# A change to a kernel

A Trainium2 kernel in Tile for eight cores. Each change is traced through the code before it is run; then its result is given, and at the end why.

## The inputs

From the reference program:

~~~python
D_MODEL = 1024
BATCH = 1
SEQ = 256
DEPTH = 2
N_MIXERS = 2
N_SELF_HEADS = 12
N_MEM_HEADS = 4
HEAD_DIM = 64
SELF_WIDTH = N_SELF_HEADS * HEAD_DIM
MEM_WIDTH = N_MEM_HEADS * HEAD_DIM
MIX_WIDTH = SELF_WIDTH + MEM_WIDTH
N_MEM = 256
D_FF = -(-8 * D_MODEL // (3 * 256)) * 256
FOX_Q_BLOCK = 128
MOBA_BLOCK = 256
MOBA_TOPK = 3
MOBA_Q_CHUNK = 32
N_FOX_LAYERS = (DEPTH + 1) // 2
N_MOBA_LAYERS = DEPTH // 2
FOX_PROJ = 3 * SELF_WIDTH + N_SELF_HEADS + MEM_WIDTH
MOBA_PROJ = 3 * SELF_WIDTH + MEM_WIDTH
NEG = -1e30
RMS_EPS = 1e-6
kernel_name = "hybrid_fox_moba_memory_trunk"
_drawn_inputs = setup_float32
def setup_float32(seed: int = 0) -> dict:
    key = jax.random.key(0)
    ks = jax.random.split(key, 14)
    f32 = jnp.float32
    x = jax.random.normal(ks[0], (BATCH, SEQ, D_MODEL), f32)
    mem = jax.random.normal(ks[1], (BATCH, N_MEM, D_MODEL), f32)
    norm_mix = 1.0 + 0.02 * jax.random.normal(ks[2], (DEPTH, D_MODEL), f32)
    norm_mem = 1.0 + 0.02 * jax.random.normal(ks[3], (DEPTH, D_MODEL), f32)
    norm_ffn = 1.0 + 0.02 * jax.random.normal(ks[4], (DEPTH, D_MODEL), f32)
    norm_final = 1.0 + 0.02 * jax.random.normal(ks[5], (D_MODEL,), f32)
    w_in_fox = jax.random.normal(ks[6], (N_FOX_LAYERS, D_MODEL, FOX_PROJ), f32) * D_MODEL ** -0.5
    b_fgate = jax.random.uniform(ks[7], (N_FOX_LAYERS, N_SELF_HEADS), f32, 1.0, 4.0)
    w_in_moba = jax.random.normal(ks[8], (N_MOBA_LAYERS, D_MODEL, MOBA_PROJ), f32) * D_MODEL ** -0.5
    w_mem_kv = jax.random.normal(ks[9], (DEPTH, D_MODEL, 2 * MEM_WIDTH), f32) * D_MODEL ** -0.5
    w_out = jax.random.normal(ks[10], (DEPTH, MIX_WIDTH, D_MODEL), f32) * MIX_WIDTH ** -0.5
    w_gate_up = jax.random.normal(ks[11], (DEPTH, D_MODEL, 2 * D_FF), f32) * D_MODEL ** -0.5
    w_down = jax.random.normal(ks[12], (DEPTH, D_FF, D_MODEL), f32) * D_FF ** -0.5
    return {"x": x, "mem": mem, "norm_mix": norm_mix, "norm_mem": norm_mem,
            "norm_ffn": norm_ffn, "norm_final": norm_final, "w_in_fox": w_in_fox,
            "b_fgate": b_fgate, "w_in_moba": w_in_moba, "w_mem_kv": w_mem_kv,
            "w_out": w_out, "w_gate_up": w_gate_up, "w_down": w_down}
def setup_float32(seed=0):
    import zlib
    import numpy as np
    out = dict(_drawn_inputs(seed))
    spreads = {}
    factors = {'norm_mix': 3.76, 'norm_mem': 8.0, 'norm_ffn': 2.828, 'norm_final': 2.701}
    for name, (base, spread) in spreads.items():
        noise = np.random.default_rng([zlib.crc32(name.encode()), seed]).standard_normal(out[name].shape)
        drawn = base * np.exp(spread * noise) if base else spread * noise
        out[name] = __import__('jax').numpy.asarray(drawn.astype(out[name].dtype))
    for name, factor in factors.items():
        out[name] = (out[name] * factor).astype(out[name].dtype)
    return out
def setup_inputs():
    return {k: jnp.asarray(v).astype(jnp.bfloat16) for k, v in setup_float32(0).items()}
~~~

## The kernel

This version passes the check below. Parts that the changes do not touch are left out, as marked.

~~~python
import numpy as np
from contextlib import ExitStack
from concourse import mybir, bass
GROUPS = [list(range(8))]
BF = mybir.dt.bfloat16
HF = mybir.dt.float16
F32 = mybir.dt.float32
A = mybir.AluOpType
AF = mybir.ActivationFunctionType
AX = mybir.AxisListType
ET = mybir.EngineType
FF = 352
# ... lines 13 to 43 left out
        self.name, self.eng, self.dur, self.fn = name, eng, dur, fn
        self.dep_names, self.alloc, self.free, self.xfer = list(deps), len(alloc), len(free), xfer
class Planner:
    def __init__(self, banks, tune, gates):
        self.ops, self.by, self.banks, self.tune, self.gates = [], {}, banks, tune, gates
    def op(self, name, eng, dur, fn, deps=(), alloc=(), free=(), xfer=None):
# ... lines 50 to 69 left out
    def plan(self):
# ... lines 71 to 80 left out
        while live:
# ... lines 82 to 109 left out
            for _ in range(o.alloc):
                bank_t.remove(min(bank_t))
            for _ in range(o.free):
                bank_t.append(o.end + 0.1)
            live.remove(o)
            if o.eng == "SP":
                sp_seq.pop(0)
            order.append(o)
            for u in o.users:
                u.left -= 1
                u.ready = max(u.ready, o.avail if o.xfer else o.end + _lat(o.eng, u.eng))
                if not u.left:
                    live.append(u)
# ... lines 123 to 175 stand in the diff
    out = outs[0][0]
    pid = nc.sync.partition_id()
    self_core = pid < 6
    pid_a = nc.scalar.partition_id()
    mem_core = pid_a > 5
    mem_sel = (pid + 2) >> 3
    ctab = nc.inline_tensor(_core_table(), name="core_table")
# ... lines 183 to 185 left out
    with ExitStack() as st:
# ... lines 187 to 190 left out
        wpp = st.enter_context(tc.psum_pool(name="warm", bufs=1))
        def ps(name, dtype=F32):
            return pp.tile([128, 512 if dtype == F32 else 1024], dtype, name=name, tag="ps")
        def W(name, shape, dtype=BF):
            return wp.tile(shape, dtype, name=name)
        def T(name, shape, dtype=F32):
            return tp.tile(shape, dtype, name=name)
# ... lines 198 to 208 left out
        st.enter_context(tc.manual_schedule(engines={ET.PE, ET.Activation, ET.DVE, ET.Pool, ET.SP}))
        def bcast(dst, src, **kw):
            s = sems.pop(0)
            inc = cc.remote_dma_broadcast_einops(dst, src, remote_sem=s, **kw)
            cc.wait_inc(s, inc, acquire=[dst])
# ... lines 214 to 217 left out
        kv_sb = W("kv_sb", [128, 2, 1024])
        gr = W("gr", [32, 128])
        ct = W("ct", [128, 4], F32)
        bfg = W("bfg", [128, 2])
        gfin = W("gfin", [128, 128])
        xc = W("xc", [128, 2, 128])
        wf = W("wf", [128, 8, 2])
        wq = [W(f"wq{l}", [128, 8, 128]) for l in range(2)]
        wk = [W(f"wk{l}", [128, 8, 128]) for l in range(2)]
        wv = [W(f"wv{l}", [128, 8, 128]) for l in range(2)]
        wo = [W(f"wo{l}", [128, 8, 128]) for l in range(2)]
        wg = [W(f"wg{l}", [128, 8, FF]) for l in range(2)]
        wu = [W(f"wu{l}", [128, 8, FF]) for l in range(2)]
# ... lines 231 to 234 left out
        ld = nc.sync.dma_start
        def rows2(a):
            return a.rearrange("(t p) d -> p t d", p=128)
        def wsrc(a, off, n, k0=0, kn=8):
# ... lines 239 to 246 left out
        def reads(tile, inst):
            for i in first_reader[tile.name]:
                dep(inst, i, "either load")
# ... lines 250 to 259 left out
        def load_gu(l, w, off, k0, kn):
            return [ld(out=w[l][:, k0:k0 + kn, :], in_=wsrc(ins["w_gate_up"][l], pid * FF + off, FF, k0, kn))]
        def load_d(l, part):
            if part < 2:
                return [ld(out=wda[l][:, part, :], in_=ins["w_down"][l, 128 * part:128 * part + 128, :])]
            return [ld(out=wdb[l][:], in_=ins["w_down"][l, 256:352, :])]
# ... lines 266 to 268 left out
        P = Planner(7, TUNE, GATES)
        V = {}
        P0 = P.op
        def load(name, fn, dur, deps=()):
            P0(name, "SP", 0.45, fn, deps=deps, xfer=(1.0, dur, 0.9))
        def bc(name, fn, dep_, dur=0.73):
            P0(name, "POOL", 0.06, fn, deps=[dep_], xfer=(0.42, dur, 0.35))
        identb = W("identb", [128, 128])
# ... lines 277 to 282 stand in the diff
        vpad = per("vpad", [128, 2, 192])
        vmem = [ap.tile([128, 2, 192], HF, name=f"vmem{t}") for t in range(2)]
        act = per("act", [128, 384])
        warm_ps = wpp.tile([128, 512], F32, name="warm_ps")
        gT = W("gT", [128, 32], F32)
        gkv = W("gkv", [128, 8], F32)
        nl0 = ap.tile([128, 2, 2], HF, name="nl0")
        nl1 = ap.tile([128, 2], HF, name="nl1")
        def warm(n):
            for _ in range(n):
                nc.tensor.matmul(warm_ps[:], lhsT=wsrc_t[:, 0:128], rhs=wsrc_t[:], start=True, stop=True)
        nc.vector.memset(gr[:], 0.0)
        nc.vector.memset(wsrc_t[:], 0.0)
        nc.gpsimd.memset(identb[:], 0.0)
        nc.gpsimd.affine_select(out=identb[:], in_=identb[:], compare_op=A.not_equal, fill=1.0,
                                base=0, pattern=[[-1, 128]], channel_multiplier=1)
# ... lines 299 to 304 stand in the diff
        nc.gpsimd.memset(M[:], 0.0)
        nc.gpsimd.affine_select(out=M[:], in_=M[:], compare_op=A.is_ge, fill=-1e30, base=0,
                                pattern=[[-1, 256]], channel_multiplier=1)
        P0("consts", "POOL", 3.6, lambda: None)
        def zero_pads():
            for t in range(2):
                nc.gpsimd.memset(vpad[0][t][:], 0.0)
            for t in range(2):
                for l in range(2):
                    nc.gpsimd.memset(act[l][t][:, FF:], 0.0)
# ... lines 315 to 317 left out
        P0("pid", "SP", 0.0, lambda: None)
        for t in range(2):
            load(f"x{t}", lambda t=t: ld(out=x_sb[:, t, :], in_=ins["x"][0, 128 * t:128 * t + 128, :]), 0.78)
        P0("pid_load", "SP", 0.95, lambda: None)
# ... lines 322 to 326 left out
        def small():
# ... lines 328 to 341 left out
        INST = {}
        def gload(name, fn, dur):
            def go():
                for i in fn():
                    dep(i, INST[GATES[name]], "after that step's instruction")
            load(name, go, dur)
        def m_(ssq, scale, eps, name):
            V[name + "_m"] = T(name + "_m", [128, 1])
            nc.vector.tensor_scalar(V[name + "_m"][:], V[ssq][:], scale / 1024, V[eps][:] if isinstance(eps, str) else eps,
                                    op0=A.mult, op1=A.add)
        def pow_(name):
            V[name] = ap.tile([128, 1], F32, name=name)
            nc.gpsimd.tensor_tensor(V[name][:], V[name + "_m"][:], neghalf[:], op=A.pow)
        def inv_sqrt(name, ssq, scale, eps, deps):
            P0(name + "_m", "DVE", 0.1, lambda: m_(ssq, scale, eps, name), deps=deps)
            P0(name, "POOL", 0.51, lambda: pow_(name), deps=[name + "_m"])
        xT = ap.tile([128, 8, 256], HF, name="xT")
        kvT = ap.tile([128, 8, 256], HF, name="kvT")
        memT = ap.tile([128, 8, 256], HF, name="memT")
        def square(name, src, t, eng):
            junk = T("junk", [128, 1024], BF)
            V[name] = ap.tile([128, 1], F32, name=name)
            if eng == "ACT":
                i = nc.scalar.activation(junk[:], src[:, t, :], AF.Square, accum_out=V[name][:])
            else:
# ... lines 367 to 411 stand in the diff
        def fps_f():
            V["fps"] = ps("fps")
            for t in range(2):
                for k in range(8):
                    nc.tensor.matmul(V["fps"][:, 2 * t:2 * t + 2], lhsT=xT[:, k, 128 * t:128 * t + 128], rhs=wf[:, k, :],
                                     start=(k == 0), stop=(k == 7))
        P0("fps", "PE", 0.4, fps_f, deps=XG + ["wf"], alloc=[1])
        def z_f():
            V["z"] = T("z", [128, 2, 2])
            nc.vector.tensor_tensor(V["z"][:], V["fps"][:, 0:4].rearrange("p (t h) -> p t h", t=2),
                                    bfg[:].unsqueeze(1).to_broadcast([128, 2, 2]), op=A.add)
        P0("z", "DVE", 0.08, z_f, deps=["fps", "bfg"], free=[1])
        def ln_f():
            az = T("az", [128, 2, 2])
            nc.scalar.activation(az[:], V["z"][:], AF.Abs)
            e = T("e", [128, 2, 2])
            nc.scalar.activation(e[:], az[:], AF.Exp, scale=-1.0)
# ... lines 429 to 431 left out
        def nl_f():
            nl = T("nl", [128, 2, 2])
# ... lines 434 to 436 left out
        sc, sc2, epss, epss4, xs = [], [], [], [], []
# ... lines 438 to 447 left out
        def ds_f(t):
            nc.vector.tensor_scalar(ds[t][:], identh[:], V[f"s{t}"][:], None, op0=A.mult)
        def xs_f(t):
            V[f"xs{t}"] = c = ap.tile([128, 128], HF, name=f"xs{t}")
            nc.gpsimd.tensor_scalar(c[:], xc[:, t, :], V[f"s{t}"][:], None, op0=A.mult)
        for t in range(2):
            inv_sqrt(f"s{t}", f"xssq{t}", 1.0, 1.0, [f"xsq{t}"])
            P0(f"scales{t}", "POOL", 0.9, lambda t=t: scales(t), deps=[f"s{t}"])
            P0(f"ds{t}", "DVE", 0.13, lambda t=t: ds_f(t), deps=[f"s{t}"])
            P0(f"xs{t}", "POOL", 0.58, lambda t=t: xs_f(t), deps=[f"s{t}", "xc"])
        def v3(p):
            return p.rearrange("p (h d) -> p h d", h=2)
        Q = [ap.tile([128, 256], HF, name=f"Q{l}") for l in range(2)]
        K = [ap.tile([128, 256], HF, name=f"K{l}") for l in range(2)]
        kmem = ap.tile([128, 256], HF, name="kmem")
        def wide(name, w, src):
            V[name] = p = ps(name)
            for k in range(8):
# ... lines 466 to 474 stand in the diff
            for t in range(2):
                for k in range(8):
                    i = nc.tensor.matmul(p[:, 128 * t:128 * t + 128], lhsT=src[:, k, 128 * t:128 * t + 128], rhs=w[:, k, :],
# ... lines 478 to 484 stand in the diff
        P0("v0", "DVE", 0.4, v0_f, deps=["vps", "zero_pads"], free=[1])
# ... lines 486 to 492 stand in the diff
                   deps=[f"mT{t}{part}"], free=[1])
        MG = [f"mG{t}{p}" for t in range(2) for p in "ab"]
        def bias(l, t):
            S = V[f"S{l}{t}"] = [ps(f"S{t}{h}") for h in range(2)]
            for h in range(2):
                s = S[h]
                def decay(j, cols, **kw):
                    src = nl0[:, j, h:h + 1] if l == 0 else nl1[:, h:h + 1]
                    nc.tensor.matmul(s[:, cols], lhsT=src.to_broadcast([128, 128]),
                                     rhs=U[:, 0:cols.stop - cols.start], **kw)
                if t == 0:
                    nc.tensor.matmul(s[:, 0:256], lhsT=identb[:], rhs=M[:], start=True, stop=False)
                    decay(0, slice(0, 128), start=False, stop=False)
                else:
                    decay(0, slice(0, 256), start=True, stop=False)
                    decay(1, slice(128, 256), start=False, stop=False)
                    nc.tensor.matmul(s[:, 128:256], lhsT=identb[:], rhs=M[:, 0:128], start=False, stop=False)
        def scores(l, t):
            S = V[f"S{l}{t}"]
            ts = slice(128 * t, 128 * t + 128)
            for h in range(2):
                hs = slice(64 * h, 64 * h + 64)
                if l == 1 and t == 0:
                    nc.tensor.matmul(S[h][:, 128:256], lhsT=Q[l][hs, ts], rhs=kmem[hs, 128:256], start=False, stop=False)
                    nc.tensor.matmul(S[h][:, 0:128], lhsT=Q[l][hs, ts], rhs=K[l][hs, 0:128], start=False, stop=True)
                else:
# ... lines 519 to 526 stand in the diff
            def ex(h):
# ... lines 528 to 534 stand in the diff
                nc.vector.reciprocal(rc[:], V["sm" + n][:])
                V["rc" + n] = T("rcx", [128, 2, 64], HF)
                nc.vector.tensor_copy(V["rc" + n][:], rc[:].unsqueeze(2).to_broadcast([128, 2, 64]))
            def tr(h):
                V[f"pt{n}{h}"] = ps("pT", HF)
                for b in range(2):
                    nc.tensor.transpose(V[f"pt{n}{h}"][:, 128 * b:128 * b + 128], V[f"pr{n}{h}"][:, 128 * b:128 * b + 128], identh[:])
            def cp(h):
                V[f"pts{n}{h}"] = T("pts", [128, 256], HF)
                (nc.vector.tensor_copy if h == 0 else nc.scalar.copy)(V[f"pts{n}{h}"][:], V[f"pt{n}{h}"][:, 0:256])
            def rb():
                V["rb" + n] = ps("rb")
                nc.tensor.matmul(V["rb" + n][:, 0:128], lhsT=V["rc" + n][:].rearrange("p h d -> p (h d)"),
                                 rhs=ds[t][:], start=True, stop=True)
            def rbs():
                V["rbs" + n] = T("rbs", [128, 128], HF)
# ... lines 551 to 563 left out
            for h in range(2):
# ... lines 565 to 568 left out
                P0(f"pv{n}{h}", "PE", 0.14, lambda h=h: pv(h), deps=[f"cp{n}{h}"] + vdeps + ([f"pv{n}0"] if h else []),
                   alloc=[1] if h == 0 else [])
            P0("rd" + n, "DVE", 0.28, rd, deps=[f"ex{n}0", f"ex{n}1"])
            P0("rb" + n, "PE", 0.07, rb, deps=["rd" + n, f"ds{t}"], alloc=[1])
            P0("rbs" + n, "DVE", 0.2, rbs, deps=["rb" + n], free=[1])
            P0("hpay" + n, "DVE", 0.2, ev, deps=[f"pv{n}1", "rbs" + n], free=[1])
            bc("hd" + n, lambda: bcast(hd_all[l][t][:], V["hpay" + n][:], repeat="R (a k) t -> S (R a) k t", sizes=dict(k=8)), "hpay" + n)
        def ssq_share(key, src, dep_, sall, sname):
            def sq():
                V["sq" + key] = T("sq", [128, 128], BF)
                nc.scalar.activation(V["sq" + key][:], V[src][:, 0:128], AF.Square)
            def mm():
                V["sqp" + key] = ps("sqps")
                nc.tensor.matmul(V["sqp" + key][:, 0:1], lhsT=V["sq" + key][:], rhs=onesb[:], start=True, stop=True)
            def cpy():
                V["sp" + key] = T("sp", [128, 1])
                INST["sp" + key] = nc.vector.tensor_copy(V["sp" + key][:], V["sqp" + key][:, 0:1])
            P0("sq" + key, "ACT", 0.2, sq, deps=[src, dep_])
            P0("sqp" + key, "PE", 0.03, mm, deps=["sq" + key], alloc=[1])
            P0("sp" + key, "DVE", 0.07, cpy, deps=["sqp" + key], free=[1])
# ... lines 589 to 598 stand in the diff
                nc.scalar.copy(V[name + "_hi"][:], V[src][:, 0:128])
            def lo():
                V[name + "_lo"] = ap.tile([128, 128], HF, name=name + "_lo")
                nc.vector.tensor_tensor(V[name + "_lo"][:], V[src][:, 0:128], V[name + "_hi"][:], op=A.subtract)
            P0(name + "_hi", "ACT", 0.16, hi, deps=dep_)
            P0(name, "DVE", 0.2, lo, deps=[name + "_hi"], free=[1])
        def carry(p, name, **kw):
            nc.tensor.matmul(p[:, 0:128], lhsT=identh[:], rhs=V[name + "_hi"][:], start=True, stop=False)
            nc.tensor.matmul(p[:, 0:128], lhsT=identh[:], rhs=V[name + "_lo"][:], start=False, stop=False)
        def attn_out(l, t):
            n = f"{l}{t}"
            def mm():
                V["wo" + n] = p = ps("wops")
                if l == 0:
                    nc.tensor.matmul(p[:, 0:128], lhsT=V[f"xs{t}"][:], rhs=identh[:], start=True, stop=False)
                else:
                    carry(p, f"h2{t}")
                for k in range(8):
                    nc.tensor.matmul(p[:, 0:128], lhsT=wo[l][:, k, :], rhs=hd_all[l][t][:, k, :], start=False, stop=(k == 7))
# ... lines 618 to 625 stand in the diff
            ssq_total("rh" + n, "s1a" + n, s1_all[l][t], 4.0, f"epssq{t}")
        def ffn(l, t):
            n = f"{l}{t}"
            def c_f():
                V["c" + n] = T("c", [128, 1])
                nc.vector.tensor_scalar(V["c" + n][:], V["rh" + n][:], V["rh" + n][:], V[f"sdbl{t}"][:], op0=A.mult, op1=A.mult)
            def gu(nm, w, c0, c1, o):
                if o == 0:
                    V[nm + n] = ps(nm)
                for k in range(8):
                    nc.tensor.matmul(V[nm + n][:, o:o + c1 - c0], lhsT=h1_all[l][t][:, k, :], rhs=w[l][:, k, c0:c1], start=(k == 0), stop=(k == 7))
            def th(i, src, w):
                V[f"th{n}{i}"] = T(f"th{i}", [128, w])
                INST[f"th{i}{n}"] = nc.scalar.activation(V[f"th{n}{i}"][:], V[src + n][:, 0:w], AF.Tanh, scale=V["rh" + n][:])
            def sg(i, src, w):
                V[f"sg{n}{i}"] = T(f"sg{i}", [128, w])
# ... lines 642 to 650 left out
            def cp(i):
                w = (256, 128)[i]
                V[f"aT{n}{i}"] = T(f"aT{i}", [128, w], HF)
                INST[f"aT{i}{n}"] = nc.vector.tensor_copy(V[f"aT{n}{i}"][:], V[f"aTp{n}{i}"][:, 0:w])
            def down(b, js):
                if "part" + n not in V:
                    V["part" + n] = ap.tile([128, 8, 128], HF, name="part" + n)
                ws = [(wda[l][:, 0, :], 128), (wda[l][:, 1, :], 128), (wdb[l][:, :], 96)]
                if 0 in js:
                    V[f"dp{n}{b}"] = ps("dps")
                for j in js:
                    w, m = ws[j]
                    nc.tensor.matmul(V[f"dp{n}{b}"][:], lhsT=V[f"aT{n}{j // 2}"][0:m, 128 * (j % 2):128 * (j % 2) + 128],
                                     rhs=w[0:m, 512 * b:512 * b + 512], start=(j == 0), stop=(j == 2))
            def dcp(b):
                INST[f"part{n}{b}"] = (nc.scalar.copy if b == 0 else nc.vector.tensor_copy)(
# ... lines 667 to 675 stand in the diff
            P0("th1" + n, "ACT", 0.23, lambda: th(1, "gu", 96), deps=["gu" + n, "rh" + n])
            P0("sg1" + n, "DVE", 0.17, lambda: sg(1, "gu", 96), deps=["th1" + n])
            P0("ac1" + n, "DVE", 0.24, lambda: ac(1, "gu", 128, 96), deps=["sg1" + n, "c" + n, "zero_pads"], free=[1])
            P0("aTp0" + n, "PE", 0.14, lambda: tr(0), deps=["ac0" + n], alloc=[1])
            P0("aT0" + n, "DVE", 0.2, lambda: cp(0), deps=["aTp0" + n], free=[1])
# ... lines 681 to 689 stand in the diff
        def sum0(t):
            n = f"0{t}"
            def mm():
                V[f"sum{t}"] = p = ps("sps")
                carry(p, "h1" + n)
                for k in range(8):
                    nc.tensor.matmul(p[:, 0:128], lhsT=pd_all[0][t][:, k, :], rhs=identh[:], start=False, stop=(k == 7))
            def pay():
# ... lines 698 to 704 stand in the diff
            ssq_total(f"r2{t}", f"s2a{t}", s2_all[0][t], 1.0, f"epss{t}")
        def proj1(t):
            aT = h2_all[0][t]
            ts = slice(128 * t, 128 * t + 128)
            def mm(j, w):
                V[f"p1{j}{t}"] = p = ps("p1" + j)
                for k in range(8):
                    nc.tensor.matmul(p[:, 0:128], lhsT=aT[:, k, :], rhs=w[:, k, :], start=(k == 0), stop=(k == 7))
            def scale(j):
                V[f"{j}s{t}"] = T(j + "s", [128, 128], HF)
                nc.scalar.activation(V[f"{j}s{t}"][:], V[f"p1{j}{t}"][:, 0:128], AF.Copy, scale=V[f"r2{t}"][:])
            def rs():
                V[f"rs{t}"] = T("rs", [128, 1])
                nc.vector.tensor_scalar(V[f"rs{t}"][:], V[f"r2{t}"][:], ct[:, 0:1], None, op0=A.mult)
# ... lines 719 to 722 left out
                V[f"{j}T{t}"] = ps(j + "T", HF)
# ... lines 724 to 733 left out
            P0(f"K1{t}", "DVE", 0.27, lambda: nc.vector.scalar_tensor_tensor(K[1][:, ts], V[f"kT{t}"][:, 0:128], ct[:, 0:1], kmem[:, ts],
                                                                          op0=A.mult, op1=A.add), deps=[f"kT{t}", "km"], free=[1])
        def final(t):
            n = f"1{t}"
            def mm():
                V[f"y{t}"] = p = ps("yps")
                nc.tensor.matmul(p[:, 0:128], lhsT=V["h1" + n + "_hi"][:], rhs=identh[:], start=True, stop=False)
                nc.tensor.matmul(p[:, 0:128], lhsT=V["h1" + n + "_lo"][:], rhs=identh[:], start=False, stop=False)
                for k in range(8):
                    nc.tensor.matmul(p[:, 0:128], lhsT=identh[:], rhs=pd_all[1][t][:, k, :], start=False, stop=(k == 7))
            def pay():
                V[f"payf{t}"] = T("pay", [128, 128], HF)
                nc.vector.tensor_tensor(V[f"payf{t}"][:], V[f"y{t}"][:, 0:128], gfin[:], op=A.mult)
            def sq():
                junk = T("junk2", [128, 128], BF)
                V[f"spf{t}"] = T("sp", [128, 1])
                nc.scalar.activation(junk[:], V[f"y{t}"][:, 0:128], AF.Square, accum_out=V[f"spf{t}"][:])
            def out_():
# ... lines 752 to 767 stand in the diff
        gload("wo1", lambda: load_o(1), 0.77)
        gload("gfin", lambda: [ld(out=gfin[:], in_=ins["norm_final"][:].unsqueeze(0).to_broadcast([128, 128]))], 0.18)
        gload("wg1a", lambda: load_gu(1, wg, 0, 0, 4), 1.1)
        gload("wg1b", lambda: load_gu(1, wg, 0, 4, 4), 1.1)
        gload("wu1a", lambda: load_gu(1, wu, 2816, 0, 4), 1.1)
        gload("wu1b", lambda: load_gu(1, wu, 2816, 4, 4), 1.1)
        for p_, d in enumerate((0.76, 0.79, 0.6)):
            gload("wd1" + "abc"[p_], lambda p_=p_: load_d(1, p_), d)
        BD = ["nl", "M", "consts"]
        attention(0, 0, ["Q0", "K0"], BD, ["v0"])
        attention(0, 1, ["Q0", "K0"], BD, ["v0"])
        attn_out(0, 0)
# ... lines 780 to 788 stand in the diff
        P0("vm", "DVE", 0.55, vm_f, deps=["vmps", "zero_pads"], free=[1])
        sum0(0)
        sum0(1)
        proj1(0)
        attention(1, 0, ["Q10", "K10"], ["p1k0"], ["v10", "vm"])
        proj1(1)
        attention(1, 1, ["Q11", "K11", "K10"], ["p1k1"], ["v10", "v11"])
        def tanh_set():
            nc.scalar.preload_act_table_set("exp_and_others")
        P0("tanh_set", "ACT", 1.3, tanh_set, deps=["ex001", "ex011", "hpay01"])
# ... lines 799 to 801 left out
        ffn(1, 1)
        final(0)
        final(1)
        order = P.plan()
        pe = 2.6
        for o in order:
# ... lines 808 to 813 stand in the diff
~~~

## The check

Each version is built for the chip and then run in the instruction-level simulator with its race detector on. The run must end, and the outputs must be finite and agree with the reference within bounds. A version can fail by a data race, a semaphore race, a deadlock, NaN or inf, wrong values, a read of memory that it has not written, or a refusal by the build. The simulator fills memory that was never written with NaN and refuses most reads of bytes that still belong to an earlier tile. Tile gives a tile its slot at its first write; tiles of one tag take their slots in the order in which the code first writes them, while other ready work may be reordered; a deadlock over slots is found when the kernel is built. The race detector takes semaphore waits and drains, with what follows from them, as order. Queue order serves between TensorE's matmuls and transposes, except in the row-tile case below; on another engine it does not order a compute instruction's write after an earlier compute instruction's read, whatever the distance. It also counts as data races, when nothing orders them, two engines on one PSUM bank and 32-partition quadrant, reads included; two matmuls from different row tiles of one tiling mode into one bank and quadrant; and two Pool instructions in which different Q7 cores both read or both write the same 16 partitions, the cores being counted from each operand's start partition. A wait on an engine's compute instruction covers its earlier compute instructions. Most reads of SBUF or PSUM bytes last written under another tensor's name are refused, padding included.

## Change 1, to the kernel above

~~~diff
--- before.py
+++ after.py
@@ -123,53 +123,11 @@
         assert len(order) == len(self.ops), "a step never became ready"
         order.sort(key=lambda o: o.start)
         return order
-TUNE = {
-    "hpay01": 99.0, "ex010": 43.3, "spa01": 75.3, "qT1": 1.9, "bias01": 44.1, "gu11": -17.3, "dq001": 28.9,
-    "ex001": 39.5, "cp011": 25.7, "p1k1": 20.6, "sqpa11": -34.8, "hd00": 28.5, "gu01": -20.5, "gu00": 14.7,
-    "dq100": 15.7, "aT010": -7.1, "dq000": 7.8, "vm": 21.2, "xn1": -8.1, "scores10": 13.4, "dq101": 15.9, "dp110": -1.4,
-    "dp001": 23.9, "aTp001": 17.8, "sqa11": -7.5, "mx010": 21.0, "p1q0": 9.8, "wu0b": 0.9, "s1_m": -22.5, "kr0_m": 15.2,
-    "s2a0": -13.0, "ac101": 15.5, "kps": 9.0, "kG0b": -4.2, "rh00_m": 2.0, "up10": -14.1, "pd10": 6.3, "kG1b": 6.0,
-    "spb1": -3.7, "xr0": -3.3, "dp101": 4.8, "part111": 8.0, "dq010": 1.8, "wo10": -9.9, "wo01": 10.8, "y1": -4.8,
-    "tr111": 6.2, "kr1_m": -9.4, "s2a1": -2.0, "kT1": 0.6, "payf1": 24.3, "ac011": -1.2, "aTp011": 21.5, "ex101": 12.6,
-    "wu1b": -0.6, "ds0": -8.7, "scales0": 1.0, "rf0_t": 11.4, "mx000": 22.7, "pid": 8.6, "h110": 15.3, "wg0b": -11.8,
-    "pv111": 6.1, "ds1": -6.7, "rb10": 8.8, "cp010": 12.6, "nl": -0.5, "vmps": -0.2, "rf1_t": 2.4, "mx011": 24.1,
-    "xT1a": -9.4, "K10": 13.3, "gp00": 8.1, "kn1": 9.2, "bias00": -2.1, "s1a00": 1.1, "rh00_t": 9.6, "y0": 2.2,
-    "xn0": -2.7, "store0": 6.3, "sqa01": 16.9, "part011": 3.3, "h101": 21.0, "spa10": 10.1, "sqpb0": 8.1, "h20": 6.7,
-    "K0": -1.6, "xT1b": 25.2, "gfin": -13.0, "rbs11": -6.8, "r21": -14.4, "aT001": 11.0, "dp011": 9.3, "small": 7.3,
-    "r21_t": 2.0, "part001": 6.4, "s1a01": 28.1, "rd01": 1.2, "pay01": 18.0, "h101_hi": 17.3, "mT1a": -3.9, "up11": 9.8,
-    "pd11": 10.7, "ex000": 2.1, "kr1": -2.3, "xG1a": 6.6, "gu10": 5.1, "part01": 10.3, "pay00": 15.4, "ex100": 7.4,
-    "pay10": -12.7, "rf1": 5.9, "part000": 4.8, "bias11": 1.1, "kT0b": 1.7, "sqpa10": -7.9, "wg1b": 9.2, "ln": -4.9,
-    "th011": 7.2, "sg110": -2.9, "part10": -2.2, "th000": 0.3, "scores11": -1.7, "mx110": -4.7, "ex110": -13.3,
-    "c11": -13.4, "th010": 20.9, "mG0a": 2.6, "rh10_m": 12.1, "K11": -10.8, "sqpa01": 18.3, "rh01_t": 20.6, "up00": 8.0,
-    "z": -5.4, "wu1a": 0.5, "part110": 7.0, "ks1": -3.7, "rb00": 5.1, "xs0": 2.2, "mG1b": -3.0, "v0": 5.7, "rd10": 22.9,
-    "rs0": -4.6, "rd11": -14.2, "h2a0": 0.3, "r20_m": -8.3, "ks0": 2.8, "sqf0": 11.2, "mx001": 6.9, "pv001": 3.2,
-    "sg011": -9.7, "wo00": 17.7, "wq1": 1.6, "kv": -6.6, "kT1a": -4.2, "wd0b": 7.2, "rb11": -9.9, "spa11": -12.6,
-    "rh11_m": -14.1, "rs1": -0.1, "aTp110": 3.5, "h1a00": 8.9, "c00": 11.2, "ac000": 7.2, "mT0b": 10.9, "cp100": -0.3,
-    "bfg": -7.1, "xsq0": -5.5, "hpay00": 2.3, "dp000": 13.5, "part00": 6.4, "wq0": 3.1, "part100": -2.5, "pv011": 11.8,
-    "sqb1": -14.4, "v11": -4.8, "h20_hi": 6.5, "store1": 1.6, "s0_m": -12.4, "tr000": 6.4, "sqa00": 2.3, "tr110": -10.6,
-    "h1a11": -8.8, "rh11_t": -7.8, "r20_t": -0.4, "aTp010": 1.4, "hd10": 8.9, "pay20": -3.7, "kG0a": 5.9, "rh10": -0.1,
-    "tr100": 4.2, "tr101": -0.4, "c10": 7.6, "sg111": 6.4, "rb01": 11.3, "sqpa00": 13.2, "pd00": -1.6, "ex111": -12.0,
-    "wo11": -6.7, "sqa10": -3.0, "tr001": 17.1, "qs0": 0.7, "fps": 3.6, "rd00": 4.5, "sg100": 7.8, "v10": -6.6,
-    "x1": 1.3, "dp100": 4.0, "wv1": -12.6, "wd0a": -2.5, "xT0a": 2.0, "sqb0": 8.1, "p1v0": -0.8, "qT0": -0.5,
-    "rf0_m": 2.3, "tr010": 11.8, "h110_hi": -9.1, "bias10": 1.7, "h1a10": 7.6, "p1v1": -3.4, "rbs00": 2.2,
-    "aTp000": 9.8, "aT100": 12.1, "pid_load": -2.9, "hpay11": -11.8, "wd0c": 9.2, "kT0a": 9.3, "xr1_m": -2.9,
-    "gp01": 5.2, "up01": 1.1, "th001": -1.1, "dq011": 4.4, "pd01": 8.1, "fa0": 2.3, "ac010": 2.7, "gp11": 0.8,
-    "dq110": -1.3, "dq111": 6.5, "wk0": -2.8, "sqpb1": -1.3, "h21": 1.5, "r21_m": -0.7, "p1q1": 4.6, "rf1_m": -1.3,
-    "cp000": 2.5, "cp101": 0.5, "aTp101": 2.7, "rbs10": 2.7, "hpay10": -4.6, "s1a10": -2.0, "mT0a": 0.3, "xG0a": -1.6,
-    "h100_hi": -1.3, "aT000": 2.9, "xsq1": -5.0, "wv0": 4.0, "th110": 3.6, "h100": 0.2, "qs1": -2.6, "pv000": 3.0,
-    "mx101": -0.4, "ac001": 2.1, "th101": -5.1, "Q11": 0.3, "kT1b": -2.8, "pay11": -4.2, "h111_hi": -15.6, "cp001": 1.0,
-    "h21_hi": -4.5, "xT0b": -1.9, "gps": -3.1, "ksq1": 1.0, "rh00": -1.9, "kr0": 0.4, "aT110": 6.9, "xG1b": -0.3,
-    "rh10_t": -0.1, "wo1": -0.2, "sg010": -0.1, "km": -0.3, "mx111": -7.2, "part010": 5.7, "s1": 0.6, "pv010": 6.3,
-    "tr011": 6.3, "hd01": 8.4, "rh01_m": 6.3, "rh01": 9.6, "c01": 6.3, "aTp100": 6.2, "spa00": 2.0, "th100": 1.8,
-    "ac100": 1.8, "cp110": -3.3, "cp111": -3.3, "h111": -3.3, "rf0": -4.5, "payf0": 1.9, "h1a01": 2.8, "sg001": 8.3,
-    "sg101": 3.2, "dp010": 3.2, "aT011": -0.9, "aT111": 2.0, "part11": -0.6, "tanh_set": 2.5, "x0": -3.9, "gp10": 1.6,
-    "wf": 1.4, "kG1a": 5.3, "fa1": 3.0, "mG1a": 3.1, "zero_pads": 1.0, "consts": 2.8, "ex011": 4.7, "rbs01": 1.3,
-    "fs1": -1.9, "wd1a": -2.5, "xs1": -4.0,
-}
+TUNE = {}
 GATES = {
-    "wd0a": "spa00", "wd0b": "pay01", "wd0c": "pay01", "wk1": "pay00", "wv1": "spa00", "wq1": "aT101", "wo1": "spb1",
-    "gfin": "spb0", "wg1a": "aT100", "wg1b": "hpay01", "wu1a": "th101", "wu1b": "part001", "wd1a": "pay10",
-    "wd1b": "aT101", "wd1c": "part000",
+    "wk1": "spa00", "wv1": "spa01", "wq1": "th001",
+    "wo1": "part000", "gfin": "part000", "wg1a": "spb0", "wg1b": "spb1", "wu1a": "spb1", "wu1b": "spb1",
+    "wd1a": "hpay11", "wd1b": "spa11", "wd1c": "spa11",
 }
 def kernel(tc, ins, outs):
     nc = tc.nc
@@ -277,6 +235,7 @@
         identh = W("identh", [128, 128], HF)
         neghalf = W("neghalf", [128, 1], F32)
         onesb = W("onesb", [128, 1])
+        ones8 = W("ones8", [128, 8], F32)
         wsrc_t = W("warm_src", [128, 512])
         U = W("U", [128, 256], HF)
         M = W("M", [128, 256])
@@ -299,6 +258,7 @@
         nc.vector.tensor_copy(identh[:], identb[:])
         nc.gpsimd.memset(neghalf[:], -0.5)
         nc.gpsimd.memset(onesb[:], 1.0)
+        nc.gpsimd.memset(ones8[:], 1.0)
         nc.gpsimd.memset(U[:], 1.0)
         nc.gpsimd.affine_select(out=U[:], in_=U[:], compare_op=A.is_ge, fill=0.0, base=0,
                                 pattern=[[1, 256]], channel_multiplier=-1)
@@ -367,45 +327,52 @@
                 i = nc.vector.tensor_tensor_reduce(junk[:], src[:, t, :], src[:, t, :], 1.0, 0.0, A.mult, A.add, V[name][:])
             if src is kv_sb:
                 reads(kv_sb, i)
-        def norm(name, src, t, r):
-            V[name] = ap.tile([128, 1024], HF, name=name)
-            nc.vector.tensor_scalar(V[name][:], src[:, t, :], V[r][:], None, op0=A.mult)
-        def turn(name, n, k0, kn):
-            V[name] = p = ps(name, HF)
+        dgr = {}
+        def diag(nm, t):
+            dgr[nm, t] = ap.tile([128, 128], HF, name=f"diag_{nm}{t}")
+            nc.vector.tensor_scalar(dgr[nm, t][:], identh[:], V[f"{nm}r{t}"][:], None, op0=A.mult)
+        def turn(name, src, t, nm, k0, kn):
+            V[name] = p = ps(name)
             for k in range(k0, k0 + kn):
-                nc.tensor.transpose(p[:, 128 * k:128 * k + 128], V[n][:, 128 * k:128 * k + 128], identh[:])
+                i = nc.tensor.matmul(p[:, 128 * (k - k0):128 * (k - k0) + 128], lhsT=src[:, t, 128 * k:128 * k + 128], rhs=dgr[nm, t][:],
+                                 start=True, stop=True)
+                if src is kv_sb and k == k0:
+                    reads(kv_sb, i)
         def gain_dve(name, dst, t, g, k0, kn):
             nc.vector.tensor_tensor(dst[:, k0:k0 + kn, 128 * t:128 * t + 128],
-                                    V[name][:].rearrange("p (k f) -> p k f", k=8)[:, k0:k0 + kn, :],
+                                    V[name][:].rearrange("p (k f) -> p k f", k=4)[:, 0:kn, :],
                                     g[:, k0:k0 + kn].unsqueeze(2).to_broadcast([128, kn, 128]), op=A.mult)
         def gain_act(name, dst, t, g, k0, kn):
             for k in range(k0, k0 + kn):
-                nc.scalar.activation(dst[:, k, 128 * t:128 * t + 128], V[name][:, 128 * k:128 * k + 128], AF.Copy, scale=g[:, k:k + 1])
+                nc.scalar.activation(dst[:, k, 128 * t:128 * t + 128], V[name][:, 128 * (k - k0):128 * (k - k0) + 128], AF.Copy,
+                                     scale=g[:, k:k + 1])
         def gps_t():
             V["gps"] = ps("gps", BF)
             nc.tensor.transpose(V["gps"][:, 0:32], gr[:], identb[0:32, 0:32])
         P0("gps", "PE", 0.03, gps_t, deps=["small", "consts"], alloc=["gps"])
+        P0("gT", "ACT", 0.13, lambda: nc.scalar.copy(gT[:], V["gps"][:, 0:32]), deps=["gps"], free=["gps"])
         def gkv_f():
-            nc.vector.tensor_copy(gT[:], V["gps"][:, 0:32])
             tg = T("tg", [128, 8])
-            nc.vector.tensor_scalar(tg[:], gT[:, 8:16], ct[:, 3:4], None, op0=A.mult)
-            nc.vector.scalar_tensor_tensor(gkv[:], gT[:, 0:8], ct[:, 0:1], tg[:], op0=A.mult, op1=A.add)
-            nc.vector.tensor_copy(nl1[:], ct[:, 1:3])
-        P0("gT", "DVE", 0.6, gkv_f, deps=["gps"], free=["gps"])
-        P0("M", "DVE", 0.2, lambda: nc.vector.tensor_scalar(M[:], M[:], ct[:, 0:1], None, op0=A.mult), deps=["small", "consts"])
+            nc.gpsimd.tensor_scalar(tg[:], gT[:, 8:16], ct[:, 3:4], None, op0=A.mult)
+            th_ = T("tgs", [128, 8])
+            nc.gpsimd.tensor_scalar(th_[:], gT[:, 0:8], ct[:, 0:1], None, op0=A.mult)
+            nc.gpsimd.tensor_tensor(gkv[:], tg[:], th_[:], op=A.add)
+            nc.gpsimd.tensor_copy(nl1[:], ct[:, 1:3])
+        P0("gkv", "POOL", 0.75, gkv_f, deps=["gT", "small"])
+        P0("M", "ACT", 0.33, lambda: nc.scalar.activation(M[:], M[:], AF.Copy, scale=ct[:, 0:1]), deps=["small", "consts"])
         for src, nm, dst, g, engs in ((x_sb, "x", xT, gT[:, 0:8], ("ACT", "DVE")), (kv_sb, "k", kvT, gkv, ("ACT", "ACT"))):
             for t in range(2):
                 P0(f"{nm}sq{t}", engs[t], 1.05 if engs[t] == "ACT" else 1.15,
                    lambda src=src, nm=nm, t=t, e=engs[t]: square(f"{nm}ssq{t}", src, t, e), deps=[f"x{t}" if nm == "x" else "kv"])
                 inv_sqrt(f"{nm}r{t}", f"{nm}ssq{t}", 1.0, EPS, [f"{nm}sq{t}"])
-                P0(f"{nm}n{t}", "DVE", 0.4, lambda src=src, nm=nm, t=t: norm(f"{nm}n{t}", src, t, f"{nm}r{t}"), deps=[f"{nm}r{t}"])
-                for part, eng, k0, kn in (("a", "DVE", 0, 5), ("b", "ACT", 5, 3)):
-                    P0(f"{nm}T{t}{part}", "PE", 0.066 * kn, lambda nm=nm, t=t, part=part, k0=k0, kn=kn:
-                       turn(f"{nm}T{t}{part}", f"{nm}n{t}", k0, kn), deps=[f"{nm}n{t}"], alloc=[1])
-                    P0(f"{nm}G{t}{part}", eng, 0.78 if eng == "DVE" else 0.77,
+                P0(f"{nm}n{t}", "DVE", 0.13, lambda nm=nm, t=t: diag(nm, t), deps=[f"{nm}r{t}"])
+                for part, eng, k0, kn in (("a", "DVE", 0, 4), ("b", "ACT", 4, 4)):
+                    P0(f"{nm}T{t}{part}", "PE", 0.066 * kn, lambda src=src, nm=nm, t=t, part=part, k0=k0, kn=kn:
+                       turn(f"{nm}T{t}{part}", src, t, nm, k0, kn), deps=[f"{nm}n{t}"], alloc=[1])
+                    P0(f"{nm}G{t}{part}", eng, 0.65 if eng == "DVE" else 1.02,
                        lambda nm=nm, t=t, part=part, k0=k0, kn=kn, dst=dst, g=g, eng=eng:
                        (gain_dve if eng == "DVE" else gain_act)(f"{nm}T{t}{part}", dst, t, g, k0, kn),
-                       deps=[f"{nm}T{t}{part}", "gT"], free=[1])
+                       deps=[f"{nm}T{t}{part}", "gT" if nm == "x" else "gkv"], free=[1])
         XG = [f"xG{t}{p}" for t in range(2) for p in "ab"]
         KG = [f"kG{t}{p}" for t in range(2) for p in "ab"]
         P0("zero_pads", "POOL", 2.4, zero_pads, deps=["kr1"])
@@ -466,9 +433,9 @@
                 i = nc.tensor.matmul(p[:, 0:256], lhsT=w[:, k, :], rhs=src[:, k, :], start=(k == 0), stop=(k == 7))
                 if k == 0 and w.name in first_reader:
                     reads(w, i)
-        P0("qps", "PE", 0.9, lambda: wide("qps", wq[0], xT), deps=XG + ["wq0"], alloc=[1])
+        P0("qps", "PE", 1.05, lambda: wide("qps", wq[0], xT), deps=XG + ["wq0"], alloc=[1])
         P0("Q0", "ACT", 0.27, lambda: nc.scalar.activation(Q[0][:], V["qps"][:, 0:256], AF.Copy, scale=0.125), deps=["qps"], free=[1])
-        P0("kps", "PE", 0.9, lambda: wide("kps", wk[0], kvT), deps=KG + ["wk0"], alloc=[1])
+        P0("kps", "PE", 1.05, lambda: wide("kps", wk[0], kvT), deps=KG + ["wk0"], alloc=[1])
         P0("K0", "DVE", 0.33, lambda: nc.vector.tensor_copy(K[0][:], V["kps"][:, 0:256]), deps=["kps"], free=[1])
         def vps(name, w, src):
             V[name] = p = ps(name)
@@ -478,7 +445,7 @@
                                          start=(k == 0), stop=(k == 7))
                     if t == 0 and k == 0:
                         reads(w, i)
-        P0("vps", "PE", 1.0, lambda: vps("vps", wv[0], kvT), deps=KG + ["wv0"], alloc=[1])
+        P0("vps", "PE", 1.06, lambda: vps("vps", wv[0], kvT), deps=KG + ["wv0"], alloc=[1])
         def v0_f():
             for t in range(2):
                 nc.vector.tensor_copy(vpad[0][t][:, :, 0:64], v3(V["vps"][:, 128 * t:128 * t + 128]))
@@ -486,7 +453,7 @@
         for t in range(2):
             for part, eng, k0, kn in (("a", "DVE", 0, 4), ("b", "ACT", 4, 4)):
                 P0(f"mT{t}{part}", "PE", 0.066 * kn, lambda t=t, part=part, k0=k0, kn=kn:
-                   turn(f"mT{t}{part}", f"kn{t}", k0, kn), deps=[f"kn{t}", "K0"], alloc=[1])
+                   turn(f"mT{t}{part}", kv_sb, t, "k", k0, kn), deps=[f"kn{t}", "K0"], alloc=[1])
                 P0(f"mG{t}{part}", eng, 0.65 if eng == "DVE" else 1.02,
                    lambda t=t, part=part, k0=k0, kn=kn, eng=eng:
                    (gain_dve if eng == "DVE" else gain_act)(f"mT{t}{part}", memT, t, gT[:, 16:24], k0, kn),
@@ -519,8 +486,8 @@
                     nc.tensor.matmul(S[h][:, 0:256], lhsT=Q[l][hs, ts], rhs=K[l][hs, 0:256], start=False, stop=True)
         def attention(l, t, qkdeps, biasdeps, vdeps):
             n = f"{l}{t}"
-            P0("bias" + n, "PE", 0.35 if t == 0 else 0.5, lambda: bias(l, t), deps=biasdeps, alloc=[1, 1])
-            P0("scores" + n, "PE", 0.35, lambda: scores(l, t), deps=["bias" + n] + qkdeps)
+            P0("bias" + n, "PE", 0.4 if t == 0 else 0.53, lambda: bias(l, t), deps=biasdeps, alloc=[1, 1])
+            P0("scores" + n, "PE", 0.37, lambda: scores(l, t), deps=["bias" + n] + qkdeps)
             def mx(h):
                 V[f"nm{n}{h}"] = T("nm", [128, 1])
                 nc.vector.tensor_reduce(V[f"nm{n}{h}"][:], V[f"S{n}"][h][:, 0:256], axis=AX.X, op=A.max, negate=True)
@@ -528,7 +495,7 @@
                 V[f"pr{n}{h}"] = T("pr", [128, 256], HF)
                 if "sm" + n not in V:
                     V["sm" + n] = T("sm", [128, 2])
-                nc.scalar.activation(V[f"pr{n}{h}"][:], V[f"S{n}"][h][:, 0:256], AF.Exp, bias=V[f"nm{n}{h}"][:],
+                INST[f"ex{n}{h}"] = nc.scalar.activation(V[f"pr{n}{h}"][:], V[f"S{n}"][h][:, 0:256], AF.Exp, bias=V[f"nm{n}{h}"][:],
                                      accum_out=V["sm" + n][:, h:h + 1])
             def rd():
                 rc = T("rc", [128, 2])
@@ -589,10 +556,12 @@
             bc(sname, lambda: gather(sall, V["sp" + key][:]), "sp" + key, dur=0.02)
         def ssq_total(name, sname, sall, scale, eps):
             def f():
-                V[name + "_t"] = T("stot", [128, 1])
-                nc.vector.tensor_reduce(V[name + "_t"][:], sall[:].rearrange("p r o -> p (r o)"), axis=AX.X, op=A.add)
-            P0(name + "_t", "DVE", 0.13, f, deps=[sname])
-            inv_sqrt(name, name + "_t", scale, eps, [name + "_t"])
+                junk = T("junk8", [128, 8])
+                V[name + "_m"] = T(name + "_m", [128, 1])
+                nc.vector.tensor_tensor_reduce(junk[:], sall[:].rearrange("p r o -> p (r o)"), ones8[:], scale / 1024, V[eps][:],
+                                               A.mult, A.add, V[name + "_m"][:])
+            P0(name + "_m", "DVE", 0.13, f, deps=[sname])
+            P0(name, "POOL", 0.51, lambda: pow_(name), deps=[name + "_m"])
         def keep(name, src, dep_):
             def hi():
                 V[name + "_hi"] = ap.tile([128, 128], HF, name=name + "_hi")
@@ -618,8 +587,8 @@
             def pay():
                 V["pay" + n] = T("pay", [128, 128], HF)
                 INST["pay" + n] = nc.vector.tensor_scalar(V["pay" + n][:], V["wo" + n][:, 0:128], gT[:, 24 + l:25 + l], None, op0=A.mult)
-            P0("wo" + n, "PE", 0.62, mm, deps=["hd" + n, f"wo{l}"] + ([f"xs{t}"] if l == 0 else [f"h2{t}"]), alloc=[1])
-            P0("pay" + n, "DVE", 0.2, pay, deps=["wo" + n])
+            P0("wo" + n, "PE", 0.6 if l == 0 else 0.66, mm, deps=["hd" + n, f"wo{l}"] + ([f"xs{t}"] if l == 0 else [f"h2{t}"]), alloc=[1])
+            P0("pay" + n, "DVE", 0.26, pay, deps=["wo" + n])
             bc("h1a" + n, lambda: gather(h1_all[l][t], V["pay" + n][:]), "pay" + n)
             ssq_share("a" + n, "wo" + n, "pay" + n, s1_all[l][t], "s1a" + n)
             keep("h1" + n, "wo" + n, ["sqa" + n])
@@ -667,9 +636,9 @@
                     V["part" + n][:, 4 * b:4 * b + 4, :], V[f"dp{n}{b}"][:].rearrange("p (c f) -> p c f", c=4))
             P0("c" + n, "DVE", 0.2, c_f, deps=["rh" + n, f"scales{t}"])
             wd_ = [f"wg{l}a", f"wg{l}b", f"wu{l}a", f"wu{l}b"]
-            P0("gp" + n, "PE", 0.98, lambda: gu("gp", wg, 0, 256, 0), deps=["h1a" + n] + wd_[:2], alloc=[1])
-            P0("up" + n, "PE", 0.98, lambda: gu("up", wu, 0, 256, 0), deps=["h1a" + n] + wd_[2:], alloc=[1])
-            P0("gu" + n, "PE", 0.85, lambda: (gu("gu", wg, 256, FF, 0), gu("gu", wu, 256, FF, 128)), deps=["h1a" + n] + wd_, alloc=[1])
+            P0("gp" + n, "PE", 1.05, lambda: gu("gp", wg, 0, 256, 0), deps=["h1a" + n] + wd_[:2], alloc=[1])
+            P0("up" + n, "PE", 1.05, lambda: gu("up", wu, 0, 256, 0), deps=["h1a" + n] + wd_[2:], alloc=[1])
+            P0("gu" + n, "PE", 0.79, lambda: (gu("gu", wg, 256, FF, 0), gu("gu", wu, 256, FF, 128)), deps=["h1a" + n] + wd_, alloc=[1])
             P0("th0" + n, "ACT", 0.36, lambda: th(0, "gp", 256), deps=["gp" + n, "rh" + n])
             P0("sg0" + n, "DVE", 0.35, lambda: sg(0, "gp", 256), deps=["th0" + n], free=[1])
             P0("ac0" + n, "DVE", 0.39, lambda: ac(0, "up", 0, 256), deps=["sg0" + n, "up" + n, "c" + n], free=[1])
@@ -681,9 +650,9 @@
             P0("aTp1" + n, "PE", 0.07, lambda: tr(1), deps=["ac1" + n], alloc=[1])
             P0("aT1" + n, "DVE", 0.14, lambda: cp(1), deps=["aTp1" + n], free=[1])
             for b in range(2):
-                P0(f"dq{n}{b}", "PE", 0.44, lambda b=b: down(b, (0, 1)), deps=["aT0" + n, f"wd{l}a", f"wd{l}b"], alloc=[1])
+                P0(f"dq{n}{b}", "PE", 0.527, lambda b=b: down(b, (0, 1)), deps=["aT0" + n, f"wd{l}a", f"wd{l}b"], alloc=[1])
             for b in range(2):
-                P0(f"dp{n}{b}", "PE", 0.22, lambda b=b: down(b, (2,)), deps=["aT1" + n, f"dq{n}{b}", f"wd{l}c"])
+                P0(f"dp{n}{b}", "PE", 0.263, lambda b=b: down(b, (2,)), deps=["aT1" + n, f"dq{n}{b}", f"wd{l}c"])
                 P0(f"part{n}{b}", "ACT" if b == 0 else "DVE", 0.48 if b == 0 else 0.6, lambda b=b: dcp(b), deps=[f"dp{n}{b}"], free=[1])
             P0("part" + n, "POOL", 0.0, lambda: None, deps=[f"part{n}0", f"part{n}1"])
             bc("pd" + n, lambda: bcast(pd_all[l][t][:], V["part" + n][:], rearrange="R p S f -> S p R f"), "part" + n)
@@ -698,7 +667,7 @@
                 V[f"pay2{t}"] = T("pay", [128, 128], HF)
                 INST[f"pay2{t}"] = nc.vector.tensor_scalar(V[f"pay2{t}"][:], V[f"sum{t}"][:, 0:128], gT[:, 26:27], None, op0=A.mult)
             P0(f"sum{t}", "PE", 0.65, mm, deps=["pd" + n, "h1" + n], alloc=[1])
-            P0(f"pay2{t}", "DVE", 0.2, pay, deps=[f"sum{t}"])
+            P0(f"pay2{t}", "DVE", 0.26, pay, deps=[f"sum{t}"])
             bc(f"h2a{t}", lambda: gather(h2_all[0][t], V[f"pay2{t}"][:]), f"pay2{t}")
             ssq_share(f"b{t}", f"sum{t}", f"pay2{t}", s2_all[0][t], f"s2a{t}")
             keep(f"h2{t}", f"sum{t}", [f"sqb{t}"])
@@ -752,16 +721,16 @@
                 y = ap.tile([128, 1024], BF, name=f"yo{t}")
                 V[f"yo{t}"] = y
                 nc.vector.tensor_scalar(y[:], h2_all[1][t][:].rearrange("p r f -> p (r f)"), V[f"rf{t}"][:], None, op0=A.mult)
-            P0(f"y{t}", "PE", 0.6, mm, deps=["pd" + n, "h1" + n], alloc=[1])
-            P0(f"payf{t}", "DVE", 0.2, pay, deps=[f"y{t}", "gfin"])
+            P0(f"y{t}", "PE", 0.66, mm, deps=["pd" + n, "h1" + n], alloc=[1])
+            P0(f"sqf{t}", "ACT", 0.26, sq, deps=[f"y{t}"])
+            P0(f"payf{t}", "DVE", 0.2, pay, deps=[f"y{t}", f"sqf{t}", "gfin"], free=[1])
             bc(f"fa{t}", lambda: gather(h2_all[1][t], V[f"payf{t}"][:]), f"payf{t}")
-            P0(f"sqf{t}", "ACT", 0.26, sq, deps=[f"y{t}", f"payf{t}"], free=[1])
             bc(f"fs{t}", lambda: gather(s2_all[1][t], V[f"spf{t}"][:]), f"sqf{t}", dur=0.02)
             ssq_total(f"rf{t}", f"fs{t}", s2_all[1][t], 1.0, f"epss{t}")
             P0(f"yo{t}", "DVE", 0.4, out_, deps=[f"rf{t}", f"fa{t}"])
             load(f"store{t}", lambda: ld(out=out[128 * t:128 * t + 128, :], in_=V[f"yo{t}"][:]), 0.76, deps=[f"yo{t}"])
         for p_, d in enumerate((0.76, 0.79, 0.6)):
-            gload("wd0" + "abc"[p_], lambda p_=p_: load_d(0, p_), d)
+            load("wd0" + "abc"[p_], lambda p_=p_: load_d(0, p_), d)
         gload("wk1", lambda: load_k(1), 1.46)
         gload("wv1", lambda: load_v(1), 1.46)
         gload("wq1", lambda: load_q(1), 1.46)
@@ -780,9 +749,9 @@
         attn_out(0, 1)
         ffn(0, 0)
         ffn(0, 1)
-        P0("kmps", "PE", 0.9, lambda: wide("kmps", wk[1], memT), deps=MG + ["wk1"], alloc=[1])
+        P0("kmps", "PE", 1.05, lambda: wide("kmps", wk[1], memT), deps=MG + ["wk1"], alloc=[1])
         P0("km", "DVE", 0.4, lambda: nc.vector.tensor_scalar(kmem[:], V["kmps"][:, 0:256], ct[:, 3:4], None, op0=A.mult), deps=["kmps"], free=[1])
-        P0("vmps", "PE", 1.0, lambda: vps("vmps", wv[1], memT), deps=MG + ["wv1"], alloc=[1])
+        P0("vmps", "PE", 1.06, lambda: vps("vmps", wv[1], memT), deps=MG + ["wv1"], alloc=[1])
         def vm_f():
             for t in range(2):
                 nc.vector.tensor_scalar(vmem[t][:, :, 0:64], v3(V["vmps"][:, 128 * t:128 * t + 128]), ct[:, 3:4], None, op0=A.mult)
@@ -808,6 +777,6 @@
             if o.eng == "PE":
                 gap = o.start - pe - 0.2
                 if gap > 0.2:
-                    warm(int(gap / 0.45))
+                    warm(int(gap / 0.25))
                 pe = o.end
             o.fn()
~~~

### Trace

1. Hunks in the diff's order.
   - Planner tables: `TUNE` becomes empty. `GATES` loses `wd0a..c` and rewires the layer-1 loads.
   - `ones8`, F32 [128, 8], is added with a Pool memset.
   - `norm` is replaced by `diag` (four HF [128, 128] tiles). `turn` becomes four matmuls into an F32 bank. `gain_dve` and `gain_act` index from 0. `gT` moves to ACT, `gkv`/`nl1` to Pool, `M` to ACT.
   - `qps`, `kps`, `vps`, bias and scores change only in planned duration; `mT` calls the new `turn`; `ex` is also recorded in `INST`.
   - `ssq_total` becomes one `tensor_tensor_reduce`.
   - `pay`, ffn and down change only in planned durations.
   - `final`: `sqf` comes before `payf`, and the bank's free moves.
   - `wd0` goes through `load`; `warm` issues more matmuls.

2. Tables. Does anything index `TUNE` directly? The old table had no "hd11", "wg0a" or "p1k0", yet those steps exist and the old code ran, so a missing name has a default. An empty table changes order only. Each remaining `gload` name needs a `GATES` key: wk1, wv1, wq1, wo1, gfin, wg1a, wg1b, wu1a, wu1b, wd1a, wd1b, wd1c are all present. `wd0` now calls `load`, which makes no lookup.

   Each gate needs an `INST` entry.
   - "spa00", "spa01", "spa11", "spb0" and "spb1" come from `INST["sp" + key]`.
   - "th001" comes from `INST[f"th{i}{n}"]` with i=0, n="01".
   - "part000" comes from `INST[f"part{n}{b}"]`.
   - "hpay11" is set in a left-out line, but the old gate "hpay01" used the same family.

3. Can a gate close a cycle on the SP queue? Taking SP in the order written: wd0a-c, wk1 (spa00), wv1 (spa01), wq1 (th001), wo1 (part000), gfin (part000), wg1a (spb0), the rest on spb1, then wd1a (hpay11), wd1b and wd1c (spa11). spa00 and spa01 need only layer-0 attention and wo0. th001 needs wg0 and rh01. part000 needs wd0, now ungated and earlier. spb0 and spb1 follow `sum0`, which needs layer-0 weights. hpay11 needs wq1, wk1 and wv1, all earlier; spa11 needs wo1, earlier. No gate waits for a load behind it.

4. New `diag`: `dgr[nm, t]` is written by DVE from `identh` and `V[f"{nm}r{t}"]`. The step keeps the name `{nm}n{t}`, with dep `{nm}r{t}`, and `turn` deps on it. The tiles use unique names in `ap`, so no tag rotates. The removed `xn`/`kn` tiles were 2 KiB each and the new ones are 256 bytes each, so space shrinks.

5. `turn`: `lhsT=src[:, t, 128k:128k+128]`, [128 tokens, 128 features], `rhs` = diag(r). The product is [feature, token] = src·r, the same transposed value. First trip k=k0: columns 0:128; k0+1: 128:256; last k0+3: 384:512. `ps(name)` gives 512 F32, exactly one 2 KiB bank. Part "b" with k0=4 uses `k - k0`, so it also spans 0 to 512.

   Each matmul has `start=True`. The Trainium skill's PSUM page says that clears the written bits of the bank but not the data. No later matmul accumulates into these columns, so earlier blocks survive.

   Are the operand types legal? BF weights against an HF moving operand already occur in `wide` (`wq` against HF `xT`). `W` defaults to BF, so `kv_sb` is BF; the line for `x_sb` is left out, and the input is bf16. Rounding r to fp16 costs about 2^-11, replacing the old rounding of the normalized values in HF.

6. Is `kv_sb` read before either load? `reads(kv_sb, i)` is attached at k == k0. In addition, the moving operand `dgr` descends from `square`, which carries the same dependency. For `mT`, the call passes `kv_sb`, "k", with deps `kn{t}` and `K0`; these are the same diagonals, already written.

7. Gains. `gain_dve` views [128, 512] as k=4 and takes `0:kn` with kn=4, writing dst k0:k0+4. `gain_act` reads `128 * (k - k0)`. Parts (0,4) and (4,4) cover k=0..7 for xT, kvT and memT. Each half sits in its own bank, and each gain step frees it after its last read.

8. `gT` on ACT reads `gps`, a BF PSUM tile, into F32 SBUF; ScalarE may read PSUM at any dtype. It is the only reader, and the free sits there. The Pool step `gkv_f` touches `gT`, `ct`, `tg`, `tgs`, `gkv` and `nl1`, all SBUF, so the ban on Pool in PSUM does not apply. Its operands span 128 partitions from the first, so the same core handles the same 16 partitions in each instruction. `tgs` is a new tag, written before it is read.

   Consumers: k gains dep on "gkv"; x gains on "gT"; `mG` reaches both through K0. `nl1` is first read in `bias(1, t)`, which follows `p1k{t}` and hence layer 0, K0, KG and gkv. The `gkv` arithmetic is the old expression split in two.

9. `M` on ACT: Copy with a [128, 1] scale, in place, deps "small" and "consts". `BD` still names "M". The form `AF.Copy, scale=` with a pointer is used by `gain_act`. Only the engine differs.

10. `ssq_total`: product with `ones8`, scaled by scale/1024, reduced by add from the seed `V[eps][:]`. The old result was sum·scale/1024 + eps. The passing `square` gives the argument order: 1.0 is the scale, 0.0 the seed, then the ops and the accumulator. The new call fills the same places, with an AP as seed. Whether the builder takes an AP there is not printed. The vector pages allow [P, 1] scalars in general but do not name this instruction, so this stays a small open risk.

    `ones8` is written whole by the Pool memset. `V[eps]` comes from `scales{t}`, which the old `m_` needed too, with no explicit dep. `scales{t}` becomes ready at s{t}, as do ds{t} and xs{t}, a whole attention before rh. `pow_` reads `V[name + "_m"]`, now written by the reduce.

11. `final`: `sqf` (ACT) and `payf` (DVE) both read the `y` bank. Could they collide, reads included? `payf` now deps on `sqf` in the planner, and Tile serializes two engines on one bank of a tensor. The free moved to `payf`, which is now last. `fs` still deps on sqf and `fa` on payf; each target is gathered once.

12. `warm(int(gap / 0.25))`: a 3 µs gap gives 12 matmuls instead of 6, all into `warm_ps`, which has its own pool, from zeroed `wsrc_t`. PE to PE in the same full-array row tile is queue-ordered, and nobody reads it.

13. Can the new order deadlock over slots? For PSUM, the planner holds a bank from alloc until `o.end + 0.1`, and the emission order is the start order, so a freeing reader is emitted before the bank's next writer. Moved frees (`gT`, `payf`) match last readers. For `T` tags such as "pr", "pts", "pay" and "sp", the planner keeps no account, and the buffer count is in a left-out line. An emission of bufs+1 writes before the first tile's reader could block. Printed lines show neither this nor its absence. New tags are tiny, and "stot" disappears.

14. Weighing: arithmetic, shapes, banks and dependencies agree throughout. The riskiest new access is PE reading `kv_sb` directly; it is closed by `reads(kv_sb, i)` and by `dgr` deriving from `square`. What remains is possible only: a slot deadlock from the reordered plan, then refusal of the AP seed. The forecast is a pass.

Verdict before the run: it passes the check (chance of passing: 74 in 100).

### Result

The version passed the check.

## Why change 1 passed

A near version failed with a data race:

~~~text
concourse.bass_interp.WorkerRaceCondition: Worker process crashed during simulation: 1 (exit code 1), 2 (exit code 1), 3 (exit code 1), 4 (exit code 1), 5 (exit code 1), 6 (exit code 1)
Worker 1 raised bass_rust.RaceCondition: Single-core race (core 0)
READ(kv_sb_144) without proper synchronization with prior op WRITE(kv_sb_144) that updates DMAHW3_88 to 16, but this READ only waited on DMAHW3_88 >= 0. The prior op is SDMA packets on HWDGE queue of SP (qSPDynamicHW) engines 0,1,2,3,4,5,6,7,8,9,10,11,12,13,14,15 (#2 on engine 0).
[cut]
~~~

From that version to this one:

~~~diff
--- before.py
+++ after.py
@@ -335,6 +335,8 @@
             V[name] = p = ps(name)
             for k in range(k0, k0 + kn):
-                nc.tensor.matmul(p[:, 128 * (k - k0):128 * (k - k0) + 128], lhsT=src[:, t, 128 * k:128 * k + 128], rhs=dgr[nm, t][:],
+                i = nc.tensor.matmul(p[:, 128 * (k - k0):128 * (k - k0) + 128], lhsT=src[:, t, 128 * k:128 * k + 128], rhs=dgr[nm, t][:],
                                  start=True, stop=True)
+                if src is kv_sb and k == k0:
+                    reads(kv_sb, i)
         def gain_dve(name, dst, t, g, k0, kn):
             nc.vector.tensor_tensor(dst[:, k0:k0 + kn, 128 * t:128 * t + 128],
~~~

The fragile place is `turn`. In this change PE reads `kv_sb` itself, `lhsT=src[:, t, 128 * k:128 * k + 128]`, where the earlier kernel turned the DVE-made `kn` tiles. There, `kv_sb` was read by `square`, which calls `reads(kv_sb, i)`, and by `norm`, on DVE. The string that `reads` passes to `dep`, "either load", suggests a tile filled by one of alternative loads; those load lines are left out.

The line that keeps it right is `if src is kv_sb and k == k0: reads(kv_sb, i)`. It adds dependencies from the first matmul of every `kT` and `mT` group to each instruction in `first_reader[tile.name]`. The remaining matmuls of a group follow on PE.

The near version differs only by lacking this. Its run reported a READ of `kv_sb_144` that had waited only for `DMAHW3_88 >= 0`, while the SP load brings that semaphore to 16. The message does not name the reader, but of the printed reads of `kv_sb` only those in `turn` lacked the call, and adding it there alone removed the race. `dgr`, which comes from `square`, was present there too, and it did not order this read.

The rule comes from the message and the Trainium skill's DMA page: a reader must be ordered behind the load's completion, and of the load's own count only the full 16 shows it. Why the indirect path did not order this read is not printed.

On a chip. No chip run of this version is shown, and a pass in the simulator leaves that open.

The trace in hindsight. The forecast was right. Step 6 decided it, naming `reads(kv_sb, i)` at `k == k0`. One claim is false: step 14 says the read is closed "and by `dgr` deriving from `square`" (step 6 offers the same as an addition). The near version kept that derivation and still raced, so the direct dependency is the needed one. The recounted numbers hold: 12 against 6 warm matmuls for a 3 µs gap, 2 KiB against 256 bytes, 512 F32 per bank.

The pass settles for this build and simulator the doubts left open in steps 10 and 13: the AP seed `V[eps][:]` was accepted, and no slot deadlock arose. Steps 2, 5, 10 and 13 touched left-out lines: the table's default, `x_sb`'s dtype, `scales` and the tag counts.

To carry over. When a change makes another engine read directly a buffer filled by alternative loads, check that this read gets its own declared dependency on those loads; a second operand computed from the same buffer did not count as order here.
